# A change to a kernel

A Trainium2 kernel in Tile for eight cores. Each change is traced through the code before it is run; then its result is given, and at the end why.

## The inputs

From the reference program:

~~~python
D_MODEL = 1024
BATCH = 1
SEQ = 1024
DEPTH = 1
MIX_WIDTH = D_MODEL
CONV_WIDTH = MIX_WIDTH // 2
CONV_GROUPS = 8
CONV_GROUP_DIM = CONV_WIDTH // CONV_GROUPS
CONV_K = 3
SB_WIDTH = MIX_WIDTH - CONV_WIDTH
SB_HEADS = 8
SB_HEAD_DIM = SB_WIDTH // SB_HEADS
Q_BLOCK = 128
PROJ_WIDTH = 3 * CONV_WIDTH + 3 * SB_WIDTH
N_GROUPS = 4
EXPERTS_PER_GROUP = 8
N_EXPERTS = N_GROUPS * EXPERTS_PER_GROUP
TOP_K = 2
D_EXPERT = D_MODEL // 2
DISPATCH_BLOCK = 256
EPS = 1e-6
kernel_name = "hymba_conv_stickbreak_hiermoe"
_drawn_inputs = setup_float32
def setup_float32(seed: int = 0) -> dict:
    key = jax.random.key(0)
    ks = jax.random.split(key, 20)
    f32 = jnp.float32
    nrm = lambda k, shape, s: jax.random.normal(k, shape, f32) * s
    gain = lambda k, shape: 1.0 + 0.02 * jax.random.normal(k, shape, f32)
    return {
        "x": jax.random.normal(ks[0], (BATCH, SEQ, D_MODEL), f32),
        "norm_mix_w": gain(ks[1], (DEPTH, D_MODEL)),
        "w_in": nrm(ks[2], (DEPTH, D_MODEL, PROJ_WIDTH), D_MODEL ** -0.5),
        "conv_w": nrm(ks[3], (DEPTH, CONV_K, CONV_WIDTH), CONV_K ** -0.5),
        "q_norm_w": gain(ks[4], (DEPTH, SB_HEAD_DIM)),
        "k_norm_w": gain(ks[5], (DEPTH, SB_HEAD_DIM)),
        "group_norm_conv_w": gain(ks[6], (DEPTH, CONV_GROUPS, CONV_GROUP_DIM)),
        "group_norm_attn_w": gain(ks[7], (DEPTH, SB_HEADS, SB_HEAD_DIM)),
        "w_out": nrm(ks[8], (DEPTH, MIX_WIDTH, D_MODEL), MIX_WIDTH ** -0.5),
        "norm_ffn_w": gain(ks[9], (DEPTH, D_MODEL)),
        "w_group": nrm(ks[10], (DEPTH, D_MODEL, N_GROUPS), D_MODEL ** -0.5),
        "b_group": nrm(ks[11], (DEPTH, N_GROUPS), 0.01),
        "w_expert": nrm(ks[12], (DEPTH, D_MODEL, N_EXPERTS), D_MODEL ** -0.5),
        "b_expert": nrm(ks[13], (DEPTH, N_EXPERTS), 0.01),
        "w1": nrm(ks[14], (DEPTH, N_EXPERTS, D_MODEL, D_EXPERT), D_MODEL ** -0.5),
        "w3": nrm(ks[15], (DEPTH, N_EXPERTS, D_MODEL, D_EXPERT), D_MODEL ** -0.5),
        "w2": nrm(ks[16], (DEPTH, N_EXPERTS, D_EXPERT, D_MODEL), D_EXPERT ** -0.5),
    }
def setup_float32(seed=0):
    import zlib
    import numpy as np
    out = dict(_drawn_inputs(seed))
    spreads = {}
    factors = {'q_norm_w': 4.857,
     'k_norm_w': 4.541,
     'group_norm_conv_w': 3.256,
     'group_norm_attn_w': 3.355,
     'norm_ffn_w': 3.024,
     'b_group': 6.345,
     'b_expert': 5.432}
    for name, (base, spread) in spreads.items():
        noise = np.random.default_rng([zlib.crc32(name.encode()), seed]).standard_normal(out[name].shape)
        drawn = base * np.exp(spread * noise) if base else spread * noise
        out[name] = __import__('jax').numpy.asarray(drawn.astype(out[name].dtype))
    for name, factor in factors.items():
        out[name] = (out[name] * factor).astype(out[name].dtype)
    return out
def setup_inputs():
    return {k: jnp.asarray(v).astype(jnp.bfloat16) for k, v in setup_float32(0).items()}
~~~

## The kernel

This version passes the check below.

~~~python
import concourse.bass as bass
import concourse.tile as tile
from concourse import mybir
BF = mybir.dt.bfloat16
F32 = mybir.dt.float32
I32 = mybir.dt.int32
F16 = mybir.dt.float16
ALU = mybir.AluOpType
ACTF = mybir.ActivationFunctionType
AX = mybir.AxisListType
GROUPS = [list(range(8))]
EPS = 1e-6
C8 = ("core_a", "core_b", "hbm")
JT = 3
JC = JT * 128
def input_shard_spec():
    return {
        "conv_w": (None, None, C8),
        "group_norm_conv_w": (None, C8, None),
        "group_norm_attn_w": (None, C8, None),
        "w1": (None, C8, None, None),
        "w3": (None, C8, None, None),
        "w2": (None, ("core_a", "core_b"), None, "hbm"),
    }
def kernel(tc, ins, outs):
    nc = tc.nc
    out = outs[0]
    x = ins["x"][0]
    w_in = ins["w_in"][0]
    w_out = ins["w_out"][0]
    pid = nc.sync.partition_id()
    xh_dram = nc.dram_tensor("xh_all", [1024, 1024], BF)
    cpool_cm = tc.sbuf_pool(name="const", bufs=1)
    cp = cpool_cm.__enter__()
    wpool_cm = tc.sbuf_pool(name="weights", bufs=1)
    wp = wpool_cm.__enter__()
    front_cm = tc.sbuf_pool(name="front", bufs=1)
    fp = front_cm.__enter__()
    work_cm = tc.sbuf_pool(name="work", bufs=2)
    wk = work_cm.__enter__()
    win = fp.tile([128, 8, 384], BF, name="win")
    seg = [1536, 2048, 0, 512, 1024, 2560]
    w2t = wp.tile([128, 8, 4, 512], BF, name="w2t")
    w2f = w2t[:].rearrange("p e m f -> p (e m f)")
    xt = [w2f[:, i * 1024:(i + 1) * 1024] for i in range(8)]
    rows = cp.tile([24, 128], BF, name="rows")
    brow = cp.tile([1, 512], BF, name="brow")
    nc.sync.dma_start(out=xt[0], in_=x[0:128, :])
    for s, b in enumerate(seg):
        nc.sync.dma_start(
            out=win[:, :, s * 64:(s + 1) * 64],
            in_=w_in[:, bass.ds(pid * 64 + b, 64)].rearrange("(k p) c -> p k c", p=128),
        )
    nc.scalar.dma_start(out=rows[0:8, :], in_=ins["norm_mix_w"][0].rearrange("(k p) -> k p", p=128))
    nc.scalar.dma_start(out=rows[8:16, :], in_=ins["norm_ffn_w"][0].rearrange("(k p) -> k p", p=128))
    nc.scalar.dma_start(out=rows[16:17, 0:64], in_=ins["group_norm_conv_w"][0])
    nc.scalar.dma_start(out=rows[16:17, 64:128], in_=ins["group_norm_attn_w"][0])
    nc.scalar.dma_start(out=brow[0:1, 0:64], in_=ins["conv_w"][0, 1:2, :])
    nc.scalar.dma_start(out=brow[0:1, 64:128], in_=ins["conv_w"][0, 0:1, :])
    nc.scalar.dma_start(out=brow[0:1, 128:192], in_=ins["conv_w"][0, 2:3, :])
    nc.scalar.dma_start(out=brow[0:1, 192:256], in_=ins["q_norm_w"][:, :])
    nc.scalar.dma_start(out=brow[0:1, 256:320], in_=ins["k_norm_w"][:, :])
    nc.scalar.dma_start(out=brow[0:1, 320:324], in_=ins["b_group"][:, :])
    nc.scalar.dma_start(out=brow[0:1, 324:356], in_=ins["b_expert"][:, :])
    for i in range(1, 8):
        nc.sync.dma_start(out=xt[i], in_=x[i * 128:(i + 1) * 128, :])
    wout = wp.tile([128, 8, 1024], BF, name="wout")
    nc.sync.dma_start(out=wout[0:64], in_=w_out[0:512, :].rearrange("(c p) d -> p c d", p=64))
    nc.sync.dma_start(out=wout[64:128], in_=w_out[512:1024, :].rearrange("(c p) d -> p c d", p=64))
    wr = cp.tile([128, 8, 36], BF, name="wr")
    nc.scalar.dma_start(out=wr[:, :, 0:4], in_=ins["w_group"][0].rearrange("(k p) c -> p k c", p=128))
    nc.scalar.dma_start(out=wr[:, :, 4:36], in_=ins["w_expert"][0].rearrange("(k p) c -> p k c", p=128))
    xown = cp.tile([128, 1024], BF, name="xown")
    nc.sync.dma_start(out=xown[:], in_=x[bass.ds(pid * 128, 128), :])
    w1s, w3s, w2s = [], [], []
    w13 = wp.tile([128, 8, 8, 512], BF, name="w13")
    for e in range(4):
        a = w13[:, 2 * e]
        b = w13[:, 2 * e + 1]
        w1s.append(a)
        w3s.append(b)
        nc.sync.dma_start(out=a, in_=ins["w1"][0, e].rearrange("(k p) h -> p k h", p=128))
        nc.sync.dma_start(out=b, in_=ins["w3"][0, e].rearrange("(k p) h -> p k h", p=128))
    for e in range(4, 8):
        nc.sync.dma_start(out=w2t[:, e], in_=ins["w2"][0, e].rearrange("(k p) h -> p k h", p=128))
    pidv = nc.vector.partition_id()
    zb = cp.tile([128, 128], BF, name="zb")
    nc.gpsimd.memset(zb[:], 0.0)
    ob = cp.tile([128, 128], BF, name="ob")
    nc.gpsimd.memset(ob[:], 1.0)
    zf = cp.tile([128, 128], F32, name="zf")
    nc.gpsimd.memset(zf[:], 0.0)
    def diag(name, base, src, dt):
        t = cp.tile([128, 128], dt, name=name)
        nc.gpsimd.affine_select(out=t[:], in_=src[:], pattern=[[1, 128]], compare_op=ALU.not_equal,
                                fill=1.0, base=base, channel_multiplier=-1)
        return t
    identb = diag("identb", 0, zb, BF)
    identf = diag("identf", 0, zf, F32)
    S1 = diag("S1", -1, zb, BF)
    S2 = diag("S2", -2, zb, BF)
    E1 = diag("E1", 127, zb, BF)
    E2 = diag("E2", 126, zb, BF)
    maskb = cp.tile([128, 128], BF, name="maskb")
    nc.gpsimd.affine_select(out=maskb[:], in_=zb[:], pattern=[[-1, 128]], compare_op=ALU.is_gt,
                            fill=-30000.0, base=0, channel_multiplier=1)
    tri = cp.tile([128, 128], BF, name="tri")
    nc.gpsimd.affine_select(out=tri[:], in_=ob[:], pattern=[[1, 128]], compare_op=ALU.is_gt,
                            fill=0.0, base=0, channel_multiplier=-1)
    iota16 = cp.tile([128, JC], F16, name="iota16")
    nc.gpsimd.iota(iota16[:], pattern=[[1, JC]], base=0, channel_multiplier=0, allow_small_or_imprecise_dtypes=True)
    pidx = cp.tile([128, 1], F32, name="pidx")
    nc.gpsimd.iota(pidx[:], pattern=[[1, 1]], base=0, channel_multiplier=1, allow_small_or_imprecise_dtypes=True)
    tbase = cp.tile([128, 8], F32, name="tbase")
    nc.gpsimd.iota(tbase[:], pattern=[[128, 8]], base=0, channel_multiplier=0, allow_small_or_imprecise_dtypes=True)
    mhalf = cp.tile([128, 8], F32, name="mhalf")
    nc.gpsimd.memset(mhalf[:], -0.5)
    def rsq(dst, src):
        n = src.shape[-1]
        nc.gpsimd.tensor_tensor(out=dst, in0=src, in1=mhalf[:, 0:n], op=ALU.pow)
    ps_cm = tc.psum_pool(name="psA", bufs=1)
    pp = ps_cm.__enter__()
    vecs = cp.tile([128, 24], F32, name="vecs")
    pv = pp.tile([128, 512], F32, name="small", bufs=2)
    nc.tensor.matmul(pv[:, 0:17], rows[0:17, :], identb[0:17, 0:17], start=True, stop=True)
    nc.vector.tensor_copy(out=vecs[:, 0:17], in_=pv[:, 0:17])
    bc = cp.tile([128, 512], F32, name="bc")
    pb = pp.tile([128, 512], F32, name="small", bufs=2)
    nc.tensor.matmul(pb[:, 0:356], ob[0:1, :], brow[0:1, 0:356], start=True, stop=True)
    nc.vector.tensor_copy(out=bc[:, 0:356], in_=pb[:, 0:356])
    gqk = cp.tile([128, 64], F32, name="gqk")
    nc.vector.tensor_mul(out=gqk[:], in0=bc[:, 192:256], in1=bc[:, 256:320])
    w3c = bc[:, 0:192].rearrange("p (i c) -> p i c", i=3)
    gn = vecs[:, 16:17]
    Wh = fp.tile([128, 8, 384], BF, name="Wh")
    Wl = fp.tile([128, 8, 384], BF, name="Wl")
    for k in range(8):
        nc.scalar.activation(out=Wh[:, k], in_=win[:, k], func=ACTF.Copy, scale=vecs[:, k:k + 1])
        nc.vector.scalar_tensor_tensor(out=Wl[:, k], in0=win[:, k], scalar=vecs[:, k:k + 1], in1=Wh[:, k],
                                       op0=ALU.mult, op1=ALU.subtract)
    wrg = cp.tile([128, 8, 36], F32, name="wrg")
    for k in range(8):
        nc.gpsimd.tensor_scalar(out=wrg[:, k], in0=wr[:, k], scalar1=vecs[:, 8 + k:9 + k], scalar2=None, op0=ALU.mult)
    QKT = fp.tile([128, 8, 3, 128], BF, name="QKT")
    ytx = cp.tile([128, 8, 256], BF, name="ytx")
    yrx = cp.tile([128, 8, 256], BF, name="yrx")
    msx = fp.tile([128, 8], F32, name="msx")
    rstd = fp.tile([128, 8], F32, name="rstd")
    Ths, Tls, dvs, prs_, yns, scs = [], [], [], [], [], []
    W = [{} for _ in range(8)]
    def stats(lo, hi):
        for i in range(lo, hi):
            jx = wk.tile([128, 1024], BF, name="jx", bufs=1)
            nc.scalar.activation(out=jx[:], in_=xt[i], func=ACTF.Square, scale=1.0 / 32, accum_out=msx[:, i:i + 1])
        nc.gpsimd.tensor_scalar(out=msx[:, lo:hi], in0=msx[:, lo:hi], scalar1=EPS, scalar2=None, op0=ALU.add)
        rsq(rstd[:, lo:hi], msx[:, lo:hi])
    def a1(i):
        pT = pp.tile([128, 8, 128], BF, name="pT")
        for k in range(8):
            nc.tensor.transpose(pT[:, k], xt[i][:, k * 128:(k + 1) * 128], identb[:])
        xT = wk.tile([128, 8, 128], BF, name="xT")
        if i < 4:
            nc.vector.tensor_copy(out=xT[:], in_=pT[:])
        else:
            nc.scalar.copy(out=xT[:], in_=pT[:])
        W[i]["xT"] = xT
    def a2(i, l):
        if l == 0:
            W[i]["pj"] = pp.tile([128, 512], F32, name="pj", bufs=2)
        pj, xT = W[i]["pj"], W[i]["xT"]
        w = (Wh, Wl)[l]
        for k in range(8):
            nc.tensor.matmul(pj[:, 0:384], xT[:, k], w[:, k], start=(l == 0 and k == 0), stop=(l == 1 and k == 7))
        if l == 1:
            pr = wk.tile([128, 576], F32, name="pr", bufs=3)
            nc.scalar.activation(out=pr[:, 0:384], in_=pj[:, 0:384], func=ACTF.Copy, scale=rstd[:, i:i + 1])
            W[i]["pr"] = pr
    def b1(i):
        pr = W[i]["pr"]
        st = wk.tile([128, 2], F32, name="st")
        sq = wk.tile([128, 2, 64], F32, name="sq")
        for a in range(2):
            nc.vector.tensor_tensor_reduce(out=sq[:, a], in0=pr[:, a * 64:a * 64 + 64], in1=pr[:, a * 64:a * 64 + 64],
                                           scale=1.0 / 64, scalar=EPS, op0=ALU.mult, op1=ALU.add, accum_out=st[:, a:a + 1])
        rqk = wk.tile([128, 2], F32, name="rqk")
        rsq(rqk[:], st[:])
        W[i]["rqk"] = rqk
        u = wk.tile([128, 64], F32, name="u")
        nc.gpsimd.tensor_mul(out=u[:], in0=pr[:, 192:256], in1=pr[:, 256:320])
        W[i]["u"] = u
    def b2(i):
        pr, rqk, u = W[i]["pr"], W[i]["rqk"], W[i]["u"]
        kn = wk.tile([128, 64], F32, name="kn")
        nc.vector.scalar_tensor_tensor(out=kn[:], in0=pr[:, 64:128], scalar=rqk[:, 1:2], in1=gqk[:],
                                       op0=ALU.mult, op1=ALU.mult)
        qk = wk.tile([128, 3, 128], BF, name="qk")
        nc.vector.tensor_scalar(out=qk[:, 0, 0:64], in0=pr[:, 0:64], scalar1=rqk[:, 0:1], scalar2=None, op0=ALU.mult)
        nc.vector.scalar_tensor_tensor(out=qk[:, 0, 64:128], in0=pr[:, 0:64], scalar=rqk[:, 0:1], in1=qk[:, 0, 0:64],
                                       op0=ALU.mult, op1=ALU.subtract)
        knb = kn[:].unsqueeze(1).broadcast_to([128, 2, 64])
        nc.gpsimd.tensor_copy(out=qk[:, 1].rearrange("p (a d) -> p a d", a=2), in_=knb)
        nc.gpsimd.tensor_sub(out=qk[:, 2].rearrange("p (a d) -> p a d", a=2), in0=knb,
                             in1=qk[:, 1].rearrange("p (a d) -> p a d", a=2))
        W[i]["qk"] = qk
        nc.gpsimd.tensor_mul(out=pr[:, 384:576].rearrange("p (i c) -> p i c", i=3), in0=w3c,
                             in1=u[:].unsqueeze(1).broadcast_to([128, 3, 64]))
        Th = fp.tile([128, 192], BF, name=f"Th{i % 4}")
        Tl = fp.tile([128, 192], BF, name=f"Tl{i % 4}")
        nc.gpsimd.tensor_copy(out=Th[:], in_=pr[:, 320:512])
        W[i]["Th"], W[i]["Tl"] = Th, Tl
    def b2t(i):
        nc.vector.tensor_sub(out=W[i]["Tl"][:], in0=W[i]["pr"][:, 320:512], in1=W[i]["Th"][:])
    def b3q(i):
        qk = W[i]["qk"]
        pq = pp.tile([128, 3, 128], BF, name="small", bufs=2)
        for a in range(3):
            nc.tensor.transpose(pq[:, a], qk[:, a], identb[:])
        nc.scalar.copy(out=QKT[:, i], in_=pq[:])
    def b3s(i):
        Th, Tl = W[i]["Th"], W[i]["Tl"]
        sh = pp.tile([128, 128], F32, name="small", bufs=2)
        nc.tensor.matmul(sh[:], S1[:], Th[:, 0:128], start=True, stop=False)
        if i > 0:
            Ph, Pl = W[i - 1]["Th"], W[i - 1]["Tl"]
            nc.tensor.matmul(sh[:], E1[:], Ph[:, 0:128], start=False, stop=False)
            nc.tensor.matmul(sh[:], E1[:], Pl[:, 0:128], start=False, stop=False)
            nc.tensor.matmul(sh[:, 64:128], E2[:], Ph[:, 128:192], start=False, stop=False, skip_group_check=True)
            nc.tensor.matmul(sh[:, 64:128], E2[:], Pl[:, 128:192], start=False, stop=False, skip_group_check=True)
        nc.tensor.matmul(sh[:, 64:128], S2[:], Th[:, 128:192], start=False, stop=False, skip_group_check=True)
        nc.tensor.matmul(sh[:, 64:128], S2[:], Tl[:, 128:192], start=False, stop=False, skip_group_check=True)
        nc.tensor.matmul(sh[:], S1[:], Tl[:, 0:128], start=False, stop=True)
        W[i]["sh"] = sh
    def b4(i):
        pr, sh = W[i]["pr"], W[i]["sh"]
        dvf = wk.tile([128, 64], F32, name="dvf")
        nc.vector.tensor_sub(out=dvf[:], in0=sh[:, 0:64], in1=pr[:, 320:384])
        yn = wk.tile([128, 128], F32, name="yn", bufs=4)
        sc = wk.tile([128, 2], F32, name="sc", bufs=4)
        nc.vector.tensor_add(out=yn[:, 0:64], in0=sh[:, 64:128], in1=pr[:, 512:576])
        dv = fp.tile([128, 2, 64], BF, name=f"dv{i}")
        nc.gpsimd.tensor_copy(out=dv[:, 0], in_=dvf[:])
        nc.gpsimd.tensor_sub(out=dv[:, 1], in0=dvf[:], in1=dv[:, 0])
        nc.gpsimd.tensor_mul(out=yn[:, 0:64], in0=yn[:, 0:64], in1=pr[:, 128:192])
        W[i]["dv"], W[i]["yn"], W[i]["sc"] = dv, yn, sc
    def b5(i):
        yn, sc = W[i]["yn"], W[i]["sc"]
        sq3 = wk.tile([128, 64], F32, name="sq3")
        nc.vector.tensor_tensor_reduce(out=sq3[:], in0=yn[:, 0:64], in1=yn[:, 0:64], scale=1.0 / 64, scalar=EPS,
                                       op0=ALU.mult, op1=ALU.add, accum_out=sc[:, 0:1])
    def chunks(i):
        n = (i + 1) * 128
        return [(512, n), (0, 512)] if n > 512 else [(0, n)]
    def c1(i, c):
        w = W[i]
        n = (i + 1) * 128
        if c == 0:
            w["Pt"] = wk.tile([128, 1024], F32, name="Pt")
            w["hi"] = wk.tile([128, 1024], BF, name="hi")
            w["lo"] = wk.tile([128, 1024], BF, name="lo")
        if c >= len(chunks(i)):
            return
        lo_k, hi_k = chunks(i)[c]
        m = hi_k - lo_k
        ka, kb_ = lo_k // 128, hi_k // 128
        z = pp.tile([128, 512], F32, name="z") if c == 0 else pp.tile([128, 512], F32, name="pj", bufs=2)
        qs = QKT[:, i, 0]
        zz = z[:, 0:m].rearrange("p (t s) -> p t s", s=128)
        nc.tensor.matmul(zz, qs, QKT[:, ka:kb_, 1], start=True, stop=False)
        if hi_k == n:
            nc.tensor.matmul(z[:, m - 128:m], identb[:], maskb[:], start=False, stop=False, skip_group_check=True)
        nc.tensor.matmul(zz, qs, QKT[:, ka:kb_, 2], start=False, stop=True)
        kap = wk.tile([128, 512], F32, name="kap")
        nc.scalar.activation(out=kap[:, 0:m], in_=z[:, 0:m], func=ACTF.Sigmoid, scale=-0.125)
        w["kap%d" % c] = kap
    def c1s(i, c):
        if c >= len(chunks(i)):
            return
        lo_k, hi_k = chunks(i)[c]
        m = hi_k - lo_k
        Pt, kap = W[i]["Pt"], W[i]["kap%d" % c]
        init = 1.0 if c == 0 else Pt[:, hi_k:hi_k + 1]
        nc.vector.tensor_tensor_scan(out=Pt[:, lo_k:hi_k][:, ::-1], data0=kap[:, 0:m][:, ::-1],
                                     data1=kap[:, 0:m][:, ::-1], initial=init, op0=ALU.mult, op1=ALU.bypass)
    def c2(i, c):
        if c >= len(chunks(i)):
            return
        lo_k, hi_k = chunks(i)[c]
        m = hi_k - lo_k
        Pt, hi = W[i]["Pt"], W[i]["hi"]
        pt = pp.tile([128, 512], F32, name="pt" if c == 0 else "pT")
        for kb in range(m // 128):
            nc.tensor.transpose(pt[:, kb * 128:(kb + 1) * 128], Pt[:, lo_k + kb * 128:lo_k + (kb + 1) * 128], identf[:])
        nc.scalar.activation(out=hi[:, lo_k:hi_k], in_=pt[:, 0:m], func=ACTF.Copy, bias=-1.0)
        W[i]["pt%d" % c] = pt
    def c2l(i, c):
        if c >= len(chunks(i)):
            return
        lo_k, hi_k = chunks(i)[c]
        m = hi_k - lo_k
        hi, lo, pt = W[i]["hi"], W[i]["lo"], W[i]["pt%d" % c]
        nc.vector.scalar_tensor_tensor(out=lo[:, lo_k:hi_k], in0=pt[:, 0:m], scalar=1.0, in1=hi[:, lo_k:hi_k],
                                       op0=ALU.subtract, op1=ALU.subtract)
    def c3(i, c):
        if c >= len(chunks(i)):
            return
        if c == 0:
            W[i]["op"] = pp.tile([128, 192], F32, name="op")
            W[i]["done"] = 0
        hi, lo = W[i]["hi"], W[i]["lo"]
        o = W[i]["op"][:, 0:64]
        lo_k, hi_k = chunks(i)[c]
        for kb in range(lo_k // 128, hi_k // 128):
            hs_ = hi[:, kb * 128:(kb + 1) * 128]
            dv = W[kb]["dv"]
            nc.tensor.matmul(o, hs_, dv[:, 0], start=(W[i]["done"] == 0), stop=False)
            nc.tensor.matmul(o, hs_, dv[:, 1], start=False, stop=False)
            nc.tensor.matmul(o, lo[:, kb * 128:(kb + 1) * 128], dv[:, 0], start=False, stop=(W[i]["done"] == i))
            W[i]["done"] += 1
    def d1(i):
        yn, sc, op = W[i]["yn"], W[i]["sc"], W[i]["op"]
        nc.scalar.copy(out=yn[:, 64:128], in_=op[:, 0:64])
        jo = wk.tile([128, 64], F32, name="jo")
        nc.vector.tensor_tensor_reduce(out=jo[:], in0=yn[:, 64:128], in1=yn[:, 64:128], scale=1.0 / 64, scalar=EPS,
                                       op0=ALU.mult, op1=ALU.add, accum_out=sc[:, 1:2])
        rc = wk.tile([128, 2], F32, name="rc")
        rsq(rc[:], sc[:])
        W[i]["rc"] = rc
    def d1m(i):
        yn, rc = W[i]["yn"], W[i]["rc"]
        ynn = wk.tile([128, 128], F32, name="ynn")
        nc.vector.tensor_tensor(out=ynn[:].rearrange("p (a d) -> p a d", a=2), in0=yn[:].rearrange("p (a d) -> p a d", a=2),
                                in1=rc[:].unsqueeze(2).broadcast_to([128, 2, 64]), op=ALU.mult)
        W[i]["ynn"] = ynn
    def d2(i):
        py = W[i]["op"][:, 64:192]
        nc.tensor.transpose(py, W[i]["ynn"][:], identf[:])
        nc.scalar.activation(out=ytx[:, i, 0:128], in_=py, func=ACTF.Copy, scale=gn)
        nc.vector.scalar_tensor_tensor(out=ytx[:, i, 128:256], in0=py, scalar=gn, in1=ytx[:, i, 0:128],
                                       op0=ALU.mult, op1=ALU.subtract)
    EN = mybir.EngineType
    stats(0, 1)
    with tc.manual_schedule(engines={EN.PE, EN.Activation, EN.DVE, EN.Pool}):
        a1(0)
        stats(1, 2)
        def on(f, i, *r):
            if 0 <= i < 8:
                f(i, *r)
        for st_ in range(11):
            t, c, d = st_ - 1, st_ - 2, st_ - 3
            on(a2, st_, 0)
            on(b1, t)
            on(c1, c, 0)
            if d >= 0:
                c3(d, len(chunks(d)) - 1)
                d1(d)
            on(b2, t)
            on(b3q, t)
            on(c1s, c, 0)
            on(a2, st_, 1)
            on(a1, st_ + 1)
            on(c1, c, 1)
            on(b2t, t)
            on(b3s, t)
            on(b4, t)
            if st_ % 2 == 0 and st_ < 6:
                stats(st_ + 2, st_ + 4)
            on(d1m, d)
            on(c1s, c, 1)
            on(b5, t)
            on(c2, c, 0)
            on(c2l, c, 0)
            on(d2, d)
            if 0 <= c < 8 and len(chunks(c)) == 2:
                c3(c, 0)
            on(c2, c, 1)
            on(c2l, c, 1)
    ps_cm.__exit__(None, None, None)
    with tc.collective(replica_groups=GROUPS, shared_outs=[yrx[:]], sems=1) as cc:
        inc = cc.remote_dma_broadcast_einops(yrx[:], ytx[:], remote_sem=cc.sems[0], rearrange="R p S f -> S p R f")
        cc.wait_inc(cc.sems[0], inc, acquire=[yrx[:]])
    for e in (2, 3, 1, 0):
        nc.sync.dma_start(out=w2t[:, e], in_=ins["w2"][0, e].rearrange("(k p) h -> p k h", p=128))
    work_cm.__exit__(None, None, None)
    front_cm.__exit__(None, None, None)
    mid_cm = tc.sbuf_pool(name="mid", bufs=1)
    mp = mid_cm.__enter__()
    psb_cm = tc.psum_pool(name="psB", bufs=1)
    pq = psb_cm.__enter__()
    xp = pq.tile([128, 1024], F32, name="xp")
    for h in range(2):
        for r in range(8):
            for l in range(2):
                nc.tensor.matmul(xp[:, h * 512:(h + 1) * 512], yrx[:, r, l * 128:(l + 1) * 128],
                                 wout[:, r, h * 512:(h + 1) * 512], start=(r == 0 and l == 0), stop=(r == 7 and l == 1))
    X1A = mp.tile([128, 2112], F32, name="X1A")
    x1 = X1A[:, 0:1024]
    x1T = X1A[:, 1024:2048].rearrange("p (k t) -> p k t", k=8)
    ss2 = mp.tile([128, 2], F32, name="ss2")
    jk = mp.tile([128, 1024], BF, name="jk")
    pl = pq.tile([128, 36], F32, name="pl")
    for h in range(2):
        sl = slice(h * 512, (h + 1) * 512)
        nc.vector.tensor_add(out=x1[:, sl], in0=xp[:, sl], in1=xown[:, sl])
        nc.scalar.activation(out=jk[:, sl], in_=x1[:, sl], func=ACTF.Square, scale=1.0 / 32, accum_out=ss2[:, h:h + 1])
        pT2 = pq.tile([128, 4, 128], F32, name=f"pT2_{h}")
        for k in range(4):
            nc.tensor.transpose(pT2[:, k], x1[:, (4 * h + k) * 128:(4 * h + k + 1) * 128], identf[:])
        if h == 0:
            nc.vector.tensor_copy(out=x1T[:, 0:4], in_=pT2[:])
        else:
            nc.scalar.copy(out=x1T[:, 4:8], in_=pT2[:])
    for k in range(8):
        nc.tensor.matmul(pl[:], x1T[:, k], wrg[:, k], start=(k == 0), stop=(k == 7))
    ms2 = mp.tile([128, 1], F32, name="ms2")
    nc.vector.scalar_tensor_tensor(out=ms2[:], in0=ss2[:, 0:1], scalar=EPS, in1=ss2[:, 1:2], op0=ALU.add, op1=ALU.add)
    r2 = mp.tile([128, 1], F32, name="r2")
    rsq(r2[:], ms2[:])
    rms2 = mp.tile([128, 1], F32, name="rms2")
    nc.vector.reciprocal(out=rms2[:], in_=r2[:])
    xh = mp.tile([128, 1024], BF, name="xh")
    nc.vector.tensor_scalar(out=xh[:], in0=x1, scalar1=r2[:, 0:1], scalar2=None, op0=ALU.mult)
    with tc.collective(replica_groups=GROUPS, shared_outs=[xh_dram[:]], sems=1) as cc:
        inc = cc.remote_dma_broadcast_einops(xh_dram[:], xh[:], remote_sem=cc.sems[0], repeat="R p f -> S (R p) f")
        cc.wait_inc(cc.sems[0], inc, acquire=[xh_dram[:]])
    lg = mp.tile([128, 36], F32, name="lg")
    nc.vector.scalar_tensor_tensor(out=lg[:], in0=pl[:], scalar=r2[:, 0:1], in1=bc[:, 320:356], op0=ALU.mult, op1=ALU.add)
    gmx = mp.tile([128, 1], F32, name="gmx")
    nc.vector.tensor_reduce(out=gmx[:], in_=lg[:, 0:4], axis=AX.X, op=ALU.max)
    gs = mp.tile([128, 4], F32, name="gs")
    nc.vector.tensor_scalar(out=gs[:], in0=lg[:, 0:4], scalar1=gmx[:, 0:1], scalar2=None, op0=ALU.subtract)
    gmask = mp.tile([128, 4], F32, name="gmask")
    nc.vector.tensor_scalar(out=gmask[:], in0=gs[:], scalar1=0.0, scalar2=None, op0=ALU.is_ge)
    sg1 = mp.tile([128, 4], F32, name="sg1")
    nc.scalar.activation(out=sg1[:], in_=gs[:], func=ACTF.Sigmoid)
    sg2 = mp.tile([128, 4], F32, name="sg2")
    nc.scalar.activation(out=sg2[:], in_=gs[:], func=ACTF.Sigmoid, scale=-1.0)
    nc.vector.reciprocal(out=sg2[:], in_=sg2[:])
    gx = mp.tile([128, 4], F32, name="gx")
    gsum = mp.tile([128, 1], F32, name="gsum")
    nc.vector.tensor_tensor_reduce(out=gx[:], in0=sg1[:], in1=sg2[:], scale=1.0, scalar=0.0, op0=ALU.mult, op1=ALU.add,
                                   accum_out=gsum[:])
    pg = mp.tile([128, 1], F32, name="pg")
    nc.vector.reciprocal(out=pg[:], in_=gsum[:])
    gneg = mp.tile([128, 4], F32, name="gneg")
    nc.vector.tensor_scalar(out=gneg[:], in0=gmask[:], scalar1=1.0, scalar2=1e30, op0=ALU.subtract, op1=ALU.mult)
    elm = mp.tile([128, 4, 8], F32, name="elm")
    nc.vector.tensor_tensor(out=elm[:], in0=lg[:, 4:36].rearrange("p (g e) -> p g e", g=4),
                            in1=gneg[:].unsqueeze(2).broadcast_to([128, 4, 8]), op=ALU.add)
    mx8 = mp.tile([128, 8], F32, name="mx8")
    nc.vector.max(out=mx8[:], in_=elm[:].rearrange("p g e -> p (g e)"))
    vs = mp.tile([128, 1], F32, name="vs")
    nc.vector.scalar_tensor_tensor(out=vs[:], in0=mx8[:, 0:1], scalar=-1.0, in1=mx8[:, 1:2], op0=ALU.mult, op1=ALU.subtract)
    sel = mp.tile([128, 32], F32, name="sel")
    elf = elm[:].rearrange("p g e -> p (g e)")
    nc.vector.tensor_scalar(out=sel[:], in0=elf, scalar1=mx8[:, 1:2], scalar2=pg[:, 0:1], op0=ALU.is_ge, op1=ALU.mult)
    elc = mp.tile([128, 32], F32, name="elc")
    nc.vector.tensor_scalar(out=elc[:], in0=elf, scalar1=-1e4, scalar2=None, op0=ALU.max)
    ge = mp.tile([128, 32], F32, name="ge")
    nc.scalar.activation(out=ge[:], in_=elc[:], func=ACTF.Sigmoid, scale=2.0, bias=vs[:, 0:1])
    itx = mp.tile([128, 8, 8], F32, name="itx")
    irx = mp.tile([128, 8, 8], F32, name="irx")
    nc.vector.memset(itx[:], 0.0)
    nc.vector.tensor_tensor(out=itx[:, :, 0:4], in0=ge[:].rearrange("p (s e) -> p s e", s=8),
                            in1=sel[:].rearrange("p (s e) -> p s e", s=8), op=ALU.mult)
    nc.vector.tensor_copy(out=itx[:, :, 4:5].rearrange("p (g b) o -> p g (b o)", g=4),
                          in_=gmask[:].unsqueeze(2).broadcast_to([128, 4, 2]))
    nc.vector.tensor_copy(out=itx[:, :, 5:6].rearrange("p s o -> p (s o)"), in_=rms2[:, 0:1].broadcast_to([128, 8]))
    for s in range(1, 8, 2):
        nc.vector.memset(itx[:, s, 6:7], 1.0)
    with tc.collective(replica_groups=GROUPS, shared_outs=[irx[:]], sems=1) as cc:
        inc = cc.remote_dma_broadcast_einops(irx[:], itx[:], remote_sem=cc.sems[0], rearrange="R p S f -> S p R f")
        cc.wait_inc(cc.sems[0], inc, acquire=[irx[:]])
    info = mp.tile([128, 8, 8], F32, name="info")
    nc.vector.tensor_copy(out=info[:], in_=irx[:])
    mk = mp.tile([128, 8, 5], BF, name="mk")
    nc.vector.tensor_scalar(out=mk[:], in0=info[:, :, 0:5], scalar1=0.0, scalar2=None, op0=ALU.is_gt)
    ppos = pq.tile([128, 8, 5], F32, name="ppos")
    mkf = mk[:].rearrange("p t c -> p (t c)")
    nc.tensor.matmul(ppos[:].rearrange("p t c -> p (t c)"), zb[:], mkf, start=True, stop=False)
    for t in range(7):
        nc.tensor.matmul(ppos[:, t + 1:8, :], ob[:], mk[:, t:t + 1, :].broadcast_to([128, 7 - t, 5]),
                         start=False, stop=False, skip_group_check=True)
    nc.tensor.matmul(ppos[:].rearrange("p t c -> p (t c)"), tri[:], mkf, start=False, stop=True)
    pos = mp.tile([128, 8, 5], F32, name="pos")
    mneg = mp.tile([128, 8, 5], F32, name="mneg")
    nc.vector.tensor_scalar(out=mneg[:], in0=mk[:], scalar1=1.0, scalar2=-2000.0, op0=ALU.subtract, op1=ALU.mult)
    nc.vector.tensor_tensor(out=pos[:], in0=ppos[:], in1=mneg[:], op=ALU.add)
    tokc = mp.tile([128, 8, 2], BF, name="tokc")
    nc.gpsimd.tensor_copy(out=tokc[:, :, 0:1].rearrange("p t o -> p (t o)"), in_=tbase[:])
    nc.gpsimd.tensor_copy(out=tokc[:, :, 1:2].rearrange("p t o -> p (t o)"), in_=pidx[:, 0:1].broadcast_to([128, 8]))
    cols = mp.tile([128, 5, 8, 6], BF, name="cols")
    nc.gpsimd.tensor_copy(out=cols[:, :, :, 0:2], in_=tokc[:].unsqueeze(1).broadcast_to([128, 5, 8, 2]))
    for e in range(4):
        nc.vector.tensor_copy(out=cols[:, e, :, 2], in_=info[:, :, e])
        nc.vector.tensor_sub(out=cols[:, e, :, 3], in0=info[:, :, e], in1=cols[:, e, :, 2])
        nc.gpsimd.tensor_copy(out=cols[:, e, :, 4], in_=pos[:, :, 4])
        nc.gpsimd.tensor_sub(out=cols[:, e, :, 5], in0=pos[:, :, 4], in1=cols[:, e, :, 4])
    nc.gpsimd.memset(cols[:, 4, :, 2], 1.0)
    nc.gpsimd.tensor_copy(out=cols[:, 4, :, 4], in_=info[:, :, 5])
    nc.gpsimd.tensor_sub(out=cols[:, 4, :, 5], in0=info[:, :, 5], in1=cols[:, 4, :, 4])
    nc.gpsimd.memset(cols[:, 4, :, 3], 0.0)
    OHA = mp.tile([128, 4096 + 8 * JC], BF, name="OHA")
    OH = OHA[:, 0:4096].rearrange("p (e t s) -> p e t s", e=4, t=8)
    OHG = OHA[:, 4096:].rearrange("p (t s) -> p t s", t=8)
    for e in range(4):
        for t in range(8):
            nc.vector.tensor_scalar(out=OH[:, e, t], in0=iota16[:, 0:128], scalar1=pos[:, t, e:e + 1], scalar2=None, op0=ALU.is_equal)
    for t in range(8):
        nc.gpsimd.tensor_scalar(out=OHG[:, t], in0=iota16[:], scalar1=pos[:, t, 4:5], scalar2=None, op0=ALU.is_equal)
    meta = mp.tile([128, 4, 6], F32, name="meta")
    mi = mp.tile([128, 4], I32, name="mi")
    smeta = mp.tile([128, 4, 3], F32, name="smeta")
    Xg = [mp.tile([128, 1024], BF, name=f"Xg{e}") for e in range(4)]
    hx = [mp.tile([128, 516], BF, name=f"hx{e}") for e in range(4)]
    hr = [wout[:].rearrange("p c d -> p (c d)")[:, 0:4128].rearrange("p (r f) -> p r f", r=8),
          OHA[:, 0:4128].rearrange("p (r f) -> p r f", r=8)]
    hr.append(X1A[:, 0:2064].bitcast(BF).rearrange("p (r f) -> p r f", r=8))
    hr.append(mp.tile([128, 8, 516], BF, name="hr3")[:])
    hs = [mp.tile([128, 2, 516], BF, name=f"hs{e}") for e in range(4)]
    Wc = [mp.tile([128, JC], BF, name=f"Wc{e}") for e in range(8)]
    for e in range(4):
        pm = pq.tile([128, 6], F32, name="pm")
        for t in range(8):
            nc.tensor.matmul(pm[:], OH[:, e, t], cols[:, e, t], start=(t == 0), stop=(t == 7))
        nc.vector.tensor_copy(out=meta[:, e], in_=pm[:])
        nc.vector.tensor_tensor(out=smeta[:, e], in0=meta[:, e, 0:6:2], in1=meta[:, e, 1:6:2], op=ALU.add)
        nc.vector.tensor_copy(out=mi[:, e:e + 1], in_=smeta[:, e, 0:1])
        nc.gpsimd.indirect_dma_start(out=Xg[e][:], out_offset=None, in_=xh_dram[:],
                                     in_offset=bass.IndirectOffsetOnAxis(ap=mi[:, e:e + 1], axis=0),
                                     bounds_check=1023, oob_is_err=False)
        nc.vector.tensor_copy(out=hx[e][:, 512:516], in_=meta[:, e, 2:6])
    gm = mp.tile([128, JT, 6], F32, name="gm")
    gsm = mp.tile([128, JT, 3], F32, name="gsm")
    gi = mp.tile([128, JT], I32, name="gi")
    sidx = mp.tile([128, JT], I32, name="sidx")
    sidf = mp.tile([128, JT], F32, name="sidf")
    srx = mp.tile([128, 8, JT], I32, name="srx")
    gif = mp.tile([128, JT], F32, name="gif")
    xj = [mp.tile([128, 512], BF, name=f"xj{j}") for j in range(JT)]
    xh_half = xh_dram[:].rearrange("t (h f) -> (t h) f", h=2)
    for j in range(JT):
        pm = pq.tile([128, 6], F32, name="pm")
        for t in range(8):
            nc.tensor.matmul(pm[:], OHG[:, t, j * 128:(j + 1) * 128], cols[:, 4, t], start=(t == 0), stop=(t == 7))
        nc.vector.tensor_copy(out=gm[:, j], in_=pm[:])
        nc.vector.tensor_tensor(out=gsm[:, j], in0=gm[:, j, 0:6:2], in1=gm[:, j, 1:6:2], op=ALU.add)
        nc.vector.scalar_tensor_tensor(out=gif[:, j:j + 1], in0=gsm[:, j, 0:1], scalar=2.0, in1=info[:, 0, 6:7],
                                       op0=ALU.mult, op1=ALU.add)
        nc.vector.tensor_copy(out=gi[:, j:j + 1], in_=gif[:, j:j + 1])
        nc.vector.tensor_scalar(out=sidf[:, j:j + 1], in0=gsm[:, j, 1:2], scalar1=1.0, scalar2=-4096.0, op0=ALU.subtract, op1=ALU.mult)
        nc.vector.tensor_add(out=sidf[:, j:j + 1], in0=sidf[:, j:j + 1], in1=gsm[:, j, 0:1])
        nc.vector.tensor_copy(out=sidx[:, j:j + 1], in_=sidf[:, j:j + 1])
        nc.gpsimd.indirect_dma_start(out=xj[j][:], out_offset=None, in_=xh_half,
                                     in_offset=bass.IndirectOffsetOnAxis(ap=gi[:, j:j + 1], axis=0),
                                     bounds_check=2047, oob_is_err=False)
    with tc.collective(replica_groups=GROUPS, shared_outs=[srx[:]], sems=1) as cc:
        inc = cc.remote_dma_broadcast_einops(srx[:], sidx[:], remote_sem=cc.sems[0], repeat="R p f -> S p R f")
        cc.wait_inc(cc.sems[0], inc, acquire=[srx[:]])
    psb_cm.__exit__(None, None, None)
    ex_cm = tc.sbuf_pool(name="ex", bufs=2)
    ep = ex_cm.__enter__()
    psc_cm = tc.psum_pool(name="psC", bufs=1)
    pc = psc_cm.__enter__()
    gfb = vecs[:, 8:16].unsqueeze(2).broadcast_to([128, 8, 128])
    prx = w13[:, 0:3].rearrange("p j k h -> p j (k h)")
    prs = [prx[:, j].rearrange("p (r f) -> p r f", r=8) for j in range(JT)]
    w2b = [w2t[:, e] for e in range(8)]
    with tc.collective(replica_groups=GROUPS, shared_outs=hr, sems=4) as cc:
        for e in range(4):
            pg_ = pc.tile([128, 8, 128], BF, name="t")
            for k in range(8):
                nc.tensor.transpose(pg_[:, k], Xg[e][:, k * 128:(k + 1) * 128], identb[:])
            xgT = ep.tile([128, 8, 128], BF, name="xgT")
            nc.vector.tensor_tensor(out=xgT[:], in0=pg_[:], in1=gfb, op=ALU.mult)
            pa = pc.tile([128, 4, 128], F32, name="a")
            pb2 = pc.tile([128, 4, 128], F32, name="b")
            for w, ps in ((w1s[e], pa), (w3s[e], pb2)):
                for m in range(4):
                    for k in range(8):
                        nc.tensor.matmul(ps[:, m], w[:, k, m * 128:(m + 1) * 128], xgT[:, k], start=(k == 0), stop=(k == 7))
            sa = ep.tile([128, 4, 128], BF, name="sa")
            nc.scalar.activation(out=sa[:], in_=pa[:], func=ACTF.Silu)
            nc.vector.tensor_tensor(out=hx[e][:, 0:512].rearrange("p (m t) -> p m t", m=4), in0=sa[:], in1=pb2[:], op=ALU.mult)
            inc = cc.remote_dma_broadcast_einops(hr[e], hx[e][:], remote_sem=cc.sems[e], repeat="R p f -> S p R f")
            cc.wait_inc(cc.sems[e], inc, acquire=[hr[e]])
    pbuf = [mp.tile([128, 512], BF, name=f"pbuf{j}") for j in range(JT)]
    Ys = []
    pair0 = pidv // 2 * 2
    for e in range(4):
        nc.vector.tensor_copy(out=hs[e][:], in_=hr[e][:, bass.ds(pair0, 2), :])
        for s in range(2):
            sm = ep.tile([128, 2], F32, name="sm")
            nc.vector.tensor_tensor(out=sm[:], in0=hs[e][:, s, 512:516:2], in1=hs[e][:, s, 513:516:2], op=ALU.add)
            nc.vector.tensor_scalar(out=Wc[2 * e + s][:], in0=iota16[:], scalar1=sm[:, 1:2], scalar2=sm[:, 0:1],
                                    op0=ALU.is_equal, op1=ALU.mult)
            py = pc.tile([128, 512], F32, name="y", bufs=2)
            for m in range(4):
                nc.tensor.matmul(py[:], hs[e][:, s, m * 128:(m + 1) * 128], w2b[4 * s + e][:, m], start=(m == 0), stop=(m == 3))
            Y = Xg[e][:, s * 512:(s + 1) * 512]
            nc.scalar.copy(out=Y, in_=py[:])
            Ys.append(Y)
    out2 = out[0]
    prev = None
    with tc.collective(replica_groups=GROUPS, shared_outs=[t for t in prs], sems=JT) as cc:
        for j in range(JT):
            cmb = pc.tile([128, 512], F32, name="cmb", bufs=2)
            for q in range(8):
                nc.tensor.matmul(cmb[:], Wc[q][:, j * 128:(j + 1) * 128], Ys[q], start=(q == 0), stop=(q == 7))
            nc.vector.scalar_tensor_tensor(out=pbuf[j][:], in0=xj[j][:], scalar=gsm[:, j, 2:3], in1=cmb[:],
                                           op0=ALU.mult, op1=ALU.add)
            inc = cc.remote_dma_broadcast_einops(prs[j], pbuf[j][:], remote_sem=cc.sems[j], repeat="R p f -> S p R f")
            cc.wait_inc(cc.sems[j], inc, acquire=[prs[j]])
    ws = []
    for j in range(JT):
        for g in range(4):
            wi = nc.gpsimd.indirect_dma_start(out=out2, out_offset=bass.IndirectOffsetOnAxis(ap=srx[:, 2 * g, j:j + 1], axis=0),
                                              in_=prx[:, j, g * 1024:(g + 1) * 1024], in_offset=None, bounds_check=1023,
                                              oob_is_err=False)
            for p in ws:
                tc.declare_no_dep(wi.ins, p.ins, reason="the rows of two tiles are disjoint")
            ws.append(wi)
    for cm in (psc_cm, ex_cm, mid_cm, wpool_cm, cpool_cm):
        cm.__exit__(None, None, None)
~~~

## The check

Each version is built for the chip and then run in the instruction-level simulator with its race detector on. The run must end, and the outputs must be finite and agree with the reference within bounds. A version can fail by a data race, a semaphore race, a deadlock, NaN or inf, wrong values, a read of memory that it has not written, or a refusal by the build. The simulator fills memory that was never written with NaN and refuses most reads of bytes that still belong to an earlier tile. Tile gives a tile its slot at its first write; tiles of one tag take their slots in the order in which the code first writes them, while other ready work may be reordered; a deadlock over slots is found when the kernel is built.

## Change 1, to the kernel above

~~~diff
--- before.py
+++ after.py
@@ -121,11 +121,11 @@
     ps_cm = tc.psum_pool(name="psA", bufs=1)
     pp = ps_cm.__enter__()
     vecs = cp.tile([128, 24], F32, name="vecs")
-    pv = pp.tile([128, 512], F32, name="small", bufs=2)
+    pv = pp.tile([128, 512], F32, name="small")
     nc.tensor.matmul(pv[:, 0:17], rows[0:17, :], identb[0:17, 0:17], start=True, stop=True)
     nc.vector.tensor_copy(out=vecs[:, 0:17], in_=pv[:, 0:17])
     bc = cp.tile([128, 512], F32, name="bc")
-    pb = pp.tile([128, 512], F32, name="small", bufs=2)
+    pb = pp.tile([128, 512], F32, name="small")
     nc.tensor.matmul(pb[:, 0:356], ob[0:1, :], brow[0:1, 0:356], start=True, stop=True)
     nc.vector.tensor_copy(out=bc[:, 0:356], in_=pb[:, 0:356])
     gqk = cp.tile([128, 64], F32, name="gqk")
@@ -158,11 +158,8 @@
         pT = pp.tile([128, 8, 128], BF, name="pT")
         for k in range(8):
             nc.tensor.transpose(pT[:, k], xt[i][:, k * 128:(k + 1) * 128], identb[:])
-        xT = wk.tile([128, 8, 128], BF, name="xT")
-        if i < 4:
-            nc.vector.tensor_copy(out=xT[:], in_=pT[:])
-        else:
-            nc.scalar.copy(out=xT[:], in_=pT[:])
+        xT = wk.tile([128, 8, 128], BF, name="xT", bufs=3)
+        nc.vector.tensor_copy(out=xT[:], in_=pT[:])
         W[i]["xT"] = xT
     def a2(i, l):
         if l == 0:
@@ -212,13 +209,13 @@
         nc.vector.tensor_sub(out=W[i]["Tl"][:], in0=W[i]["pr"][:, 320:512], in1=W[i]["Th"][:])
     def b3q(i):
         qk = W[i]["qk"]
-        pq = pp.tile([128, 3, 128], BF, name="small", bufs=2)
+        pq = pp.tile([128, 3, 128], BF, name="small")
         for a in range(3):
             nc.tensor.transpose(pq[:, a], qk[:, a], identb[:])
         nc.scalar.copy(out=QKT[:, i], in_=pq[:])
     def b3s(i):
         Th, Tl = W[i]["Th"], W[i]["Tl"]
-        sh = pp.tile([128, 128], F32, name="small", bufs=2)
+        sh = pp.tile([128, 128], F32, name="small")
         nc.tensor.matmul(sh[:], S1[:], Th[:, 0:128], start=True, stop=False)
         if i > 0:
             Ph, Pl = W[i - 1]["Th"], W[i - 1]["Tl"]
@@ -238,31 +235,28 @@
         sc = wk.tile([128, 2], F32, name="sc", bufs=4)
         nc.vector.tensor_add(out=yn[:, 0:64], in0=sh[:, 64:128], in1=pr[:, 512:576])
         dv = fp.tile([128, 2, 64], BF, name=f"dv{i}")
+        nc.gpsimd.tensor_mul(out=yn[:, 0:64], in0=yn[:, 0:64], in1=pr[:, 128:192])
         nc.gpsimd.tensor_copy(out=dv[:, 0], in_=dvf[:])
         nc.gpsimd.tensor_sub(out=dv[:, 1], in0=dvf[:], in1=dv[:, 0])
-        nc.gpsimd.tensor_mul(out=yn[:, 0:64], in0=yn[:, 0:64], in1=pr[:, 128:192])
         W[i]["dv"], W[i]["yn"], W[i]["sc"] = dv, yn, sc
     def b5(i):
         yn, sc = W[i]["yn"], W[i]["sc"]
         sq3 = wk.tile([128, 64], F32, name="sq3")
         nc.vector.tensor_tensor_reduce(out=sq3[:], in0=yn[:, 0:64], in1=yn[:, 0:64], scale=1.0 / 64, scalar=EPS,
                                        op0=ALU.mult, op1=ALU.add, accum_out=sc[:, 0:1])
-    def chunks(i):
+    units = []
+    for i in range(8):
         n = (i + 1) * 128
-        return [(512, n), (0, 512)] if n > 512 else [(0, n)]
-    def c1(i, c):
-        w = W[i]
+        units += [(i, 512, n), (i, 0, 512)] if n > 512 else [(i, 0, n)]
+    U = [{} for _ in units]
+    def c1(j):
+        if not 0 <= j < len(units):
+            return
+        i, lo_k, hi_k = units[j]
         n = (i + 1) * 128
-        if c == 0:
-            w["Pt"] = wk.tile([128, 1024], F32, name="Pt")
-            w["hi"] = wk.tile([128, 1024], BF, name="hi")
-            w["lo"] = wk.tile([128, 1024], BF, name="lo")
-        if c >= len(chunks(i)):
-            return
-        lo_k, hi_k = chunks(i)[c]
         m = hi_k - lo_k
         ka, kb_ = lo_k // 128, hi_k // 128
-        z = pp.tile([128, 512], F32, name="z") if c == 0 else pp.tile([128, 512], F32, name="pj", bufs=2)
+        z = pp.tile([128, 512], F32, name="z", bufs=2)
         qs = QKT[:, i, 0]
         zz = z[:, 0:m].rearrange("p (t s) -> p t s", s=128)
         nc.tensor.matmul(zz, qs, QKT[:, ka:kb_, 1], start=True, stop=False)
@@ -271,51 +265,58 @@
         nc.tensor.matmul(zz, qs, QKT[:, ka:kb_, 2], start=False, stop=True)
         kap = wk.tile([128, 512], F32, name="kap")
         nc.scalar.activation(out=kap[:, 0:m], in_=z[:, 0:m], func=ACTF.Sigmoid, scale=-0.125)
-        w["kap%d" % c] = kap
-    def c1s(i, c):
-        if c >= len(chunks(i)):
+        U[j]["kap"] = kap
+    def c1s(j):
+        if not 0 <= j < len(units):
             return
-        lo_k, hi_k = chunks(i)[c]
+        i, lo_k, hi_k = units[j]
         m = hi_k - lo_k
-        Pt, kap = W[i]["Pt"], W[i]["kap%d" % c]
-        init = 1.0 if c == 0 else Pt[:, hi_k:hi_k + 1]
-        nc.vector.tensor_tensor_scan(out=Pt[:, lo_k:hi_k][:, ::-1], data0=kap[:, 0:m][:, ::-1],
+        kap = U[j]["kap"]
+        Pt = wk.tile([128, 512], F32, name="Pt", bufs=3)
+        U[j]["Pt"] = Pt
+        init = 1.0 if hi_k == (i + 1) * 128 else U[j - 1]["Pt"][:, 0:1]
+        nc.vector.tensor_tensor_scan(out=Pt[:, 0:m][:, ::-1], data0=kap[:, 0:m][:, ::-1],
                                      data1=kap[:, 0:m][:, ::-1], initial=init, op0=ALU.mult, op1=ALU.bypass)
-    def c2(i, c):
-        if c >= len(chunks(i)):
+    def c2(j):
+        if not 0 <= j < len(units):
             return
-        lo_k, hi_k = chunks(i)[c]
+        i, lo_k, hi_k = units[j]
         m = hi_k - lo_k
-        Pt, hi = W[i]["Pt"], W[i]["hi"]
-        pt = pp.tile([128, 512], F32, name="pt" if c == 0 else "pT")
+        Pt = U[j]["Pt"]
+        hi = wk.tile([128, 512], BF, name="hi", bufs=3)
+        pt = pp.tile([128, 512], F32, name="pt")
         for kb in range(m // 128):
-            nc.tensor.transpose(pt[:, kb * 128:(kb + 1) * 128], Pt[:, lo_k + kb * 128:lo_k + (kb + 1) * 128], identf[:])
-        nc.scalar.activation(out=hi[:, lo_k:hi_k], in_=pt[:, 0:m], func=ACTF.Copy, bias=-1.0)
-        W[i]["pt%d" % c] = pt
-    def c2l(i, c):
-        if c >= len(chunks(i)):
+            nc.tensor.transpose(pt[:, kb * 128:(kb + 1) * 128], Pt[:, kb * 128:(kb + 1) * 128], identf[:])
+        nc.scalar.activation(out=hi[:, 0:m], in_=pt[:, 0:m], func=ACTF.Copy, bias=-1.0)
+        U[j]["pt"], U[j]["hi"] = pt, hi
+    def c2l(j):
+        if not 0 <= j < len(units):
             return
-        lo_k, hi_k = chunks(i)[c]
+        i, lo_k, hi_k = units[j]
         m = hi_k - lo_k
-        hi, lo, pt = W[i]["hi"], W[i]["lo"], W[i]["pt%d" % c]
-        nc.vector.scalar_tensor_tensor(out=lo[:, lo_k:hi_k], in0=pt[:, 0:m], scalar=1.0, in1=hi[:, lo_k:hi_k],
+        hi, pt = U[j]["hi"], U[j]["pt"]
+        lo = wk.tile([128, 512], BF, name="lo", bufs=3)
+        nc.vector.scalar_tensor_tensor(out=lo[:, 0:m], in0=pt[:, 0:m], scalar=1.0, in1=hi[:, 0:m],
                                        op0=ALU.subtract, op1=ALU.subtract)
-    def c3(i, c):
-        if c >= len(chunks(i)):
+        U[j]["lo"] = lo
+    def c3(j):
+        if not 0 <= j < len(units):
             return
-        if c == 0:
+        i, lo_k, hi_k = units[j]
+        if hi_k == (i + 1) * 128:
             W[i]["op"] = pp.tile([128, 192], F32, name="op")
             W[i]["done"] = 0
-        hi, lo = W[i]["hi"], W[i]["lo"]
+        hi, lo = U[j]["hi"], U[j]["lo"]
         o = W[i]["op"][:, 0:64]
-        lo_k, hi_k = chunks(i)[c]
-        for kb in range(lo_k // 128, hi_k // 128):
+        for kb in range((hi_k - lo_k) // 128):
             hs_ = hi[:, kb * 128:(kb + 1) * 128]
-            dv = W[kb]["dv"]
+            dv = W[lo_k // 128 + kb]["dv"]
             nc.tensor.matmul(o, hs_, dv[:, 0], start=(W[i]["done"] == 0), stop=False)
             nc.tensor.matmul(o, hs_, dv[:, 1], start=False, stop=False)
             nc.tensor.matmul(o, lo[:, kb * 128:(kb + 1) * 128], dv[:, 0], start=False, stop=(W[i]["done"] == i))
             W[i]["done"] += 1
+    def last_tile(j):
+        return units[j][0] if 0 <= j < len(units) and units[j][1] == 0 else -1
     def d1(i):
         yn, sc, op = W[i]["yn"], W[i]["sc"], W[i]["op"]
         nc.scalar.copy(out=yn[:, 64:128], in_=op[:, 0:64])
@@ -338,42 +339,71 @@
         nc.vector.scalar_tensor_tensor(out=ytx[:, i, 128:256], in0=py, scalar=gn, in1=ytx[:, i, 0:128],
                                        op0=ALU.mult, op1=ALU.subtract)
     EN = mybir.EngineType
-    stats(0, 1)
+    stats(0, 2)
+    warm = pp.tile([128, 512], F32, name="pj", bufs=2)
     with tc.manual_schedule(engines={EN.PE, EN.Activation, EN.DVE, EN.Pool}):
+        for _ in range(60):
+            nc.tensor.matmul(warm[:, 0:128], zb[:], zb[:], start=True, stop=True)
         a1(0)
-        stats(1, 2)
+        a1(1)
         def on(f, i, *r):
             if 0 <= i < 8:
                 f(i, *r)
-        for st_ in range(11):
-            t, c, d = st_ - 1, st_ - 2, st_ - 3
-            on(a2, st_, 0)
+        pend = []
+        def slot_x(j):
+            c1(j + 1)
+            c2(j - 1)
+            c1s(j)
+        def slot_y(j):
+            c2l(j - 1)
+            if pend:
+                i = pend.pop(0)
+                d1m(i)
+                d2(i)
+            c3(j - 2)
+            i = last_tile(j - 2)
+            if i >= 0:
+                d1(i)
+                pend.append(i)
+        slots = {2: [-1], 3: [0], 4: [1], 5: [2], 6: [3, 4], 7: [5, 6]}
+        for s_ in range(8):
+            t = s_ - 1
+            sl = slots.get(s_, [])
+            a2(s_, 0)
             on(b1, t)
-            on(c1, c, 0)
-            if d >= 0:
-                c3(d, len(chunks(d)) - 1)
-                d1(d)
+            if sl:
+                slot_x(sl[0])
             on(b2, t)
+            a2(s_, 1)
+            if s_ % 2 == 0 and s_ < 6:
+                stats(s_ + 2, s_ + 4)
+            on(a1, s_ + 2)
+            if sl:
+                slot_y(sl[0])
             on(b3q, t)
-            on(c1s, c, 0)
-            on(a2, st_, 1)
-            on(a1, st_ + 1)
-            on(c1, c, 1)
             on(b2t, t)
             on(b3s, t)
             on(b4, t)
-            if st_ % 2 == 0 and st_ < 6:
-                stats(st_ + 2, st_ + 4)
-            on(d1m, d)
-            on(c1s, c, 1)
+            if len(sl) > 1:
+                slot_x(sl[1])
+                slot_y(sl[1])
             on(b5, t)
-            on(c2, c, 0)
-            on(c2l, c, 0)
-            on(d2, d)
-            if 0 <= c < 8 and len(chunks(c)) == 2:
-                c3(c, 0)
-            on(c2, c, 1)
-            on(c2l, c, 1)
+        b1(7)
+        slot_x(7)
+        b2(7)
+        b2t(7)
+        slot_y(7)
+        b3q(7)
+        b3s(7)
+        b4(7)
+        b5(7)
+        for j in range(8, 14):
+            slot_x(j)
+            slot_y(j)
+        while pend:
+            i = pend.pop(0)
+            d1m(i)
+            d2(i)
     ps_cm.__exit__(None, None, None)
     with tc.collective(replica_groups=GROUPS, shared_outs=[yrx[:]], sems=1) as cc:
         inc = cc.remote_dma_broadcast_einops(yrx[:], ytx[:], remote_sem=cc.sems[0], rearrange="R p S f -> S p R f")
~~~

### Trace

1. The diff, in order.
 - `pv`, `pb`, `pq`, `sh`: tag "small" goes from 2 PSUM slots to 1.
 - `a1`: `xT` gets 3 slots and is always copied by DVE.
 - `b4`: Pool's `yn` multiply moves ahead of the two `dv` writes.
 - `chunks` becomes a flat list `units`; `c1` takes `z` with 2 slots and no longer uses "pj".
 - `Pt`, `hi`, `lo` become 512-wide tiles with 3 slots, allocated per unit; `c2` uses only "pt".
 - `c3` uses per-unit `hi`/`lo`; `last_tile` is new.
 - `warm` (tag "pj") takes 60 matmuls.
 - The schedule becomes `slot_x`/`slot_y`, with `d1m`/`d2` put off through `pend`. Unchanged context keeps `yn` and `sc` at `bufs=4`.

2. PSUM space. After: small 1, pT 1, pj 2, z 2, pt 1, op 1, so 8 banks. Each tile is at most 2 KiB per partition (`pT` is 8*128*2 = 2048 bytes). The Trainium skill gives 8 banks of 2 KiB per partition, so this fits exactly.

3. SBUF space in bytes per partition: `Pt` 8192 to 6144, `hi` and `lo` 4096 to 3072 each, `xT` 4096 to 6144. The net is a decrease of 2048. Closed.

4. Does "small" with one slot jam? In a step `b3q(t)` writes `pq`, and ACT copies it to `QKT`. Then `b3s(t)` writes `sh`, and DVE reads it twice in `b4(t)`. Each tile's readers are traced before the next tile's first write. `pv` and `pb` have the same form. No cycle here.

5. `warm`: `zb` is memset earlier by Pool, all 128 partitions; the output is 128 fp32 columns of one bank. It is never read, and its accesses end before `pj` for tile 1 needs a slot. Tile 0 takes the other slot. Legal.

6. `units` by hand: (0,0,128), (1,0,256), (2,0,384), (3,0,512), (4,512,640), (4,0,512), (5,512,768), (5,0,512), (6,512,896), (6,0,512), (7,512,1024), (7,0,512): 12 entries, j = 0 to 11. The slots run from -1 to 13, so `c3(j - 2)` reaches 11.

7. Does `c1` read `QKT` before it is written? Step 2 slot -1 does `c1(0)`; `b3q(0)` ran in step 1. Step 6 slot 3 does `c1(4)`, tile 4; `b3q(4)` ran in step 5. Step 7 slot 5 does `c1(6)`, tile 5; `b3q(5)` ran in step 6. Slot 7 does `c1(8)`, tile 6; `b3q(6)` ran in step 7. Slot 9 does `c1(10)`, tile 7, after `b3q(7)`. All writers precede.

8. Scan carry: for j = 5, `hi_k` = 512 is not 640, so `init` is `U[4]["Pt"][:, 0:1]`, the product over keys 512 to 639, as needed. `Pt(4)` is last read in slot 5 by `c2(4)` and by this scan. `Pt(7)`, which needs its slot back, comes in slot 7. `hi(j)` is written in slot j+1 and read in slot j+2, within three slots. `c2l(j)` reads `pt` in the `slot_y` following `c2(j)`, before the next `c2`. Values and slots hold.

9. `c3` accumulation: tile 4 has `done` 0 at unit 4 (key block 4) and 1 to 4 at unit 5 (blocks 0 to 3), so one start and one stop. `op` has one slot. `slot_y` runs `d2` of the pending tile before `c3` opens a new `op`: slot 3 does `d2(0)`, then `c3(1)`. No jam there.

10. `pr` with 3 slots: `pr(s)` is written in `a2(s,1)` while `pr(s-1)` is alive until `b4(s-1)`; two live. `xT`: at `a1(s+2)`, `xT(s)` has been consumed by `a2(s,1)`, and `xT(s+1)` is alive; fits in 3. `Th{i % 4}`: `Th(4)` is written in step 5, while `Th(0)` is last read in `b3s(1)`, step 2. Fine.

11. `yn` with 4 slots: do the delayed `d1m` calls keep too many alive? `b4(i)` first writes `yn` by `nc.vector.tensor_add(out=yn[:, 0:64], ...)` in step i+1: `yn(0)` in step 1, `yn(1)` in step 2, `yn(2)` in step 3, `yn(3)` in step 4. All four slots are then taken.
 - `yn(4)` is first written by `b4(4)` in step 5 and needs `yn(0)`'s slot.
 - Step 5 has `sl = [2]`. `slot_y(2)` finds `pend` empty, does `c3(0)`, then `d1(0)`, then `pend.append(0)`. `d1(0)` writes `yn(0)[:, 64:128]` and reads it in a reduction, but this is not the last access.
 - The last reader is `d1m(0)`, `nc.vector.tensor_tensor(out=ynn..., in0=yn...)`. It is popped only by the next `slot_y`, that is `slot_y(3)`, in step 6.
 - So in DVE's written order `b4(4)` stands before `d1m(0)`. The first waits for a slot that only the second releases.

12. Can the reader be moved ahead? The block is `tc.manual_schedule(engines={EN.PE, EN.Activation, EN.DVE, EN.Pool})`, which names DVE. Its definition is not printed, but its name and the hand interleaving indicate that the written order is kept on these engines. Both instructions are on DVE, and the Trainium skill describes VectorE's queue as strict FIFO. With that order kept, the wait closes on itself.

13. Does the prior code have this tightness? Before, `d1m(i)` ran in step i+3 and `b4(i+2)` earlier in that step; `yn(i+4)` came in step i+5. At most three were live, so 4 slots sufficed. Now tile 0 lives from step 1 to step 6, past four successors. The constant 4 was not raised with the delay.

14. `sc`, also 4 slots: `sc(4)` is first written in `b5(4)`, end of step 5. `sc(0)` is last read by `rsq(rc[:], sc[:])` in `d1(0)`, earlier in step 5. This one closes.

15. `b4` reorder on Pool: the multiply touches only `yn` and `pr`, the `dv` pair only `dvf` and `dv`. Independent; values unchanged.

16. Weighing: arithmetic, banks and data order hold. The one fault is the fifth `yn` tile, whose first write stands ahead of the release of the first on the same engine. It does not depend on timing, and a slot deadlock is detected while building, before any values exist. The remaining doubt is whether the manual schedule lets `d1m(0)` overtake. The forecast is a deadlock.

Verdict before the run: it deadlocks (chance of passing: 6 in 100).

### Result

The version deadlocked.

~~~text
concourse.bass_interp.DeadlockException: Deadlock detected!
Tile yn_802 (needed by I-804, InstTensorTensor from kernel.py::236) is waiting for a slot of tag 'yn' (without tag= or offset=, a tile's tag is its name) of pool 'work' (bufs=4); all of that tag's slots are held by yn_438, yn_525, yn_608, yn_703.
If the tiles on a line above must be live at the same time, raise bufs= for their tag or give some of them another tag.
Core 0, ins I-806, InstTensorTensor from kernel.py::238 deadlocked waiting for instruction I-804, InstTensorTensor from kernel.py::236 to complete in instruction I-806
Core 0, ins I-807, InstTensorCopy from kernel.py::239 deadlocked waiting for instruction I-806, InstTensorTensor from kernel.py::238 to start in instruction I-807
Core 0, ins I-808, InstTensorTensor from kernel.py::240 deadlocked waiting for instruction I-807, InstTensorCopy from kernel.py::239 to complete in instruction I-808
Core 0, ins I-810, InstCustomDveAnt from kernel.py::245 deadlocked waiting for instruction I-806, InstTensorTensor from kernel.py::238 to complete in instruction I-810
Core 0, ins I-810, InstCustomDveAnt from kernel.py::245 deadlocked waiting for instruction I-804, InstTensorTensor from kernel.py::236 to start in instruction I-810
Core 0, ins I-822, InstCustomDveAnt from kernel.py::180 deadlocked waiting for instruction I-810, InstCustomDveAnt from kernel.py::245 to start in instruction I-822
Core 0, ins I-823, InstCustomDveAnt from kernel.py::180 deadlocked waiting for instruction I-822, InstCustomDveAnt from kernel.py::180 to start in instruction I-823
Core 0, ins I-825, InstTensorTensor from kernel.py::120 deadlocked waiting for instruction I-822, InstCustomDveAnt from kernel.py::180 to complete in instruction I-825
Core 0, ins I-825, InstTensorTensor from kernel.py::120 deadlocked waiting for instruction I-823, InstCustomDveAnt from kernel.py::180 to complete in instruction I-825
Core 0, ins I-825, InstTensorTensor from kernel.py::12
~~~

## Trying a fix

Step 11 found it: `yn_802` is tile 4, whose first write in `b4(4)` is I-804 (line 236); `yn_438`, `yn_525`, `yn_608` and `yn_703` are tiles 0 to 3. The delay through `pend` is intended, so the repair supplies a fifth slot. The message is cut.

~~~diff
--- before.py
+++ after.py
@@ -232,5 +232,5 @@
         dvf = wk.tile([128, 64], F32, name="dvf")
         nc.vector.tensor_sub(out=dvf[:], in0=sh[:, 0:64], in1=pr[:, 320:384])
-        yn = wk.tile([128, 128], F32, name="yn", bufs=4)
+        yn = wk.tile([128, 128], F32, name="yn", bufs=5)
         sc = wk.tile([128, 2], F32, name="sc", bufs=4)
         nc.vector.tensor_add(out=yn[:, 0:64], in0=sh[:, 64:128], in1=pr[:, 512:576])
~~~

At `b4(4)` tiles 0 to 4 are live. `d1m(0)` in `slot_y(3)` precedes `b4(5)`, where 1 to 5 are live; at `b4(6)` and `b4(7)` four are. Five slots suffice. The fifth costs 512 bytes per partition against 2048 saved. `sc` closes with 4: `d1(0)` to `d1(3)` precede `b5(4)` to `b5(7)`. The other tags release before reuse. The remaining risk is a race or wrong value that the deadlock hid. Chance of passing: 91 in 100.

The patched version passed the check.

The run confirms that five slots on `yn` cure the fault and that the deadlock hid no other that the check finds on the simulator; the patched version was not run on a chip. It orders nothing more, and the delay through `pend` and the rest of the change stand. It gives up 512 bytes per partition. `sc` passed with 4, and the code shows no other tag to mend.

## Why change 1 failed

A tile keeps its slot until its last traced access, and a first write that waits for a slot cannot be overtaken by a release that stands behind it on the same engine. The first half is Tile's slot rule; the second comes from the manual schedule, which names DVE. Before the change `d1m(i)` ran in step i+3, so at most three `yn` tiles were live and the four slots left one spare.

On a chip. The build stops while the instructions are being ordered, so no program exists and nothing reaches a chip.

The trace in hindsight. The forecast of a deadlock was right. Step 11 decided it by placing `b4(4)` in step 5 before `d1m(0)` in step 6. Steps 2, 3, 6 and 13 hold on a recount: eight PSUM banks, a net 2048 bytes less in SBUF, 12 units, three live `yn` tiles before the change.

Step 12 rested on a guess, since the definition of `tc.manual_schedule` is not printed; I-822 waiting for I-810 to start bears out that the DVE order is kept. Step 14 closes `sc` rightly, and the patched version passed with `sc` still at 4 slots. It also leaves "small" at one slot, which bears out step 4's finding of no cycle there.

To carry over. When a hand-ordered schedule delays a tile's last reader, count for each tag how many tiles are live, the new one included, at each later first write that stands ahead of that reader, on its own engine or on another whose work it must wait for, and compare the largest count with `bufs`, including tags the diff leaves untouched.
